# A change to a kernel

A Trainium2 kernel in raw Bass. Each change is traced through the code before it is run; then its result is given, and at the end why.

## The inputs

From the reference program:

~~~python
D_MODEL = 1024
BATCH = 1
SEQ = 512
DEPTH = 2
DEC_BATCH = 1
DEC_SEQ = 32
PAST_LEN = 256
CHUNK = 64
N_A_LAYERS = DEPTH // 2
N_B_LAYERS = DEPTH - N_A_LAYERS
CONV_CH = D_MODEL
CONV_WIDTH = 31
N_HEADS = 16
QK_NOPE = 64
QK_ROPE = 32
V_HEAD = 64
KV_LORA = 256
Q_LORA = 512
ROPE_THETA = 10000.0
QBLOCK = 128
NORM_EPS = 1e-6
ATTN_SCALE = 1.0 / math.sqrt(QK_NOPE + QK_ROPE)
kernel_name = 'yoco_conformer_conv_mla_stream_step'
_drawn_inputs = setup_inputs
def setup_inputs(seed: int = 0) -> dict:
    key = jax.random.key(seed)
    ks = jax.random.split(key, 24)
    f32 = jnp.float32
    nrm = lambda k, shape, fan: jax.random.normal(k, shape, f32) * (fan ** -0.5)
    gain = lambda k, shape: 1.0 + 0.05 * jax.random.normal(k, shape, f32)
    small = lambda k, shape: 0.02 * jax.random.normal(k, shape, f32)
    return {
        'x_prompt': jax.random.normal(ks[0], (BATCH, SEQ, D_MODEL), f32),
        'x_sample': jax.random.normal(ks[1], (DEC_BATCH, DEC_SEQ, D_MODEL), f32),
        'state_conv': jax.random.normal(ks[2], (N_A_LAYERS, DEC_BATCH, CONV_WIDTH - 1, CONV_CH), f32),
        'cache_kv_latent': jax.random.normal(ks[3], (DEC_BATCH, PAST_LEN, KV_LORA), f32),
        'cache_k_rope': jax.random.normal(ks[4], (DEC_BATCH, PAST_LEN, QK_ROPE), f32),
        'g_pre': gain(ks[5], (DEPTH, D_MODEL)),
        'g_post': gain(ks[6], (DEPTH, D_MODEL)),
        'w_a_in': nrm(ks[7], (N_A_LAYERS, D_MODEL, 3 * CONV_CH), D_MODEL),
        'w_a_dw': nrm(ks[8], (N_A_LAYERS, CONV_WIDTH, CONV_CH), CONV_WIDTH),
        'b_a_dw': small(ks[9], (N_A_LAYERS, CONV_CH)),
        'g_a_ln': gain(ks[10], (N_A_LAYERS, CONV_CH)),
        'b_a_ln': small(ks[11], (N_A_LAYERS, CONV_CH)),
        'w_a_out': nrm(ks[12], (N_A_LAYERS, CONV_CH, D_MODEL), CONV_CH),
        'g_kv_in': gain(ks[13], (D_MODEL,)),
        'w_kv_a': nrm(ks[14], (D_MODEL, KV_LORA + QK_ROPE), D_MODEL),
        'g_kv_a': gain(ks[15], (KV_LORA,)),
        'w_kv_b': nrm(ks[16], (KV_LORA, N_HEADS * (QK_NOPE + V_HEAD)), KV_LORA),
        'w_b_in': nrm(ks[17], (N_B_LAYERS, D_MODEL, Q_LORA + N_HEADS * V_HEAD), D_MODEL),
        'g_q_a': gain(ks[18], (N_B_LAYERS, Q_LORA)),
        'w_q_b': nrm(ks[19], (N_B_LAYERS, Q_LORA, N_HEADS * (QK_NOPE + QK_ROPE)), Q_LORA),
        'w_b_out': nrm(ks[20], (N_B_LAYERS, N_HEADS * V_HEAD, D_MODEL), N_HEADS * V_HEAD),
    }
def setup_inputs(seed=0):
    import zlib
    import numpy as np
    out = dict(_drawn_inputs(seed))
    spreads = {}
    factors = {}
    for name, (base, spread) in spreads.items():
        noise = np.random.default_rng([zlib.crc32(name.encode()), seed]).standard_normal(out[name].shape)
        drawn = base * np.exp(spread * noise) if base else spread * noise
        out[name] = __import__('jax').numpy.asarray(drawn.astype(out[name].dtype))
    for name, factor in factors.items():
        out[name] = (out[name] * factor).astype(out[name].dtype)
    return out
~~~

## The kernel

This version passes the check below. Parts that the changes do not touch are left out, as marked.

~~~python
from contextlib import ExitStack
import concourse.bass as bass
from concourse import mybir
F32 = mybir.dt.float32
F32R = mybir.dt.float32r
BF16 = mybir.dt.bfloat16
ALU = mybir.AluOpType
ACT = mybir.ActivationFunctionType
AX_X = mybir.AxisListType.X
P = 128
D = 1024
KD = D // P
SEQ, DEC, PAST = 512, 32, 256
T = SEQ + DEC
HB = T // 2
NB = 2
# ... lines 17 to 20 left out
HEADS, NOPE, ROPE, VH = 16, 64, 32, 64
# ... lines 22 to 25 left out
WIDTH = 31
HIST = WIDTH - 1
VCOLS = HIST + SEQ + HIST + DEC
CCOLS = VCOLS - HIST
CHUNK = 64
EPS = 1e-6
SCALE = 1.0 / float(NOPE + ROPE) ** 0.5
NEG = -1e30
MROWS = SEQ // P
# ... lines 35 to 40 stand in the diff
def tap_split(j):
# ... lines 42 to 48 stand in the diff
U_AO = U_IN + 8 * KD
# ... lines 50 to 52 left out
U_G = U_Z + 2 * KD
GU = KQ + KL
U_BO = U_G + NG * GU
UNITS = U_BO + 2 * KD
FINAL_DVE, FINAL_POOL = ((0, 1, 2, 3), (4, 5, 6, 7, 3)), ((4, 5, 6, 7), (0, 1, 2))
Y_ORDER = ((0, 4, 1, 5, 2, 3, 6, 7), (4, 0, 5, 6, 1, 7, 3, 2))
F_EVACS = 12
FSTAT_SLOTS = {13: (0, 1, 4), 14: (5,), 15: (2,)}
AO_EARLY = 3
AO_AFTER = (4, 6, 8, 9, 10)
# ... lines 63 to 66 left out
ZTASK = TASKS3.index(("z", 0, 0))
C_AT, Q_AT = 4, 6
RES_BANKS = ((6, 7, 5), (6, 7, 4))
LN_RSTD = 5
SILU_BANKS = ((6, 3), (6, 7))
O_FIRST = 3
N_IN, N_LN, N_O, N_H, N_KV, N_Q, N_F = 0, 2, (4, 6), (5, 7), 8, 9, 10
def group_task(kind, m, half=0):
    eng = {"rope": "dve", "nope": "act", "k": ("act", "dve")[half], "v": ("dve", "act")[m % 2]}[kind]
# ... lines 76 to 80 left out
QTASKS = max(i for i, t in enumerate(GTASKS) if t[0] in ("rope", "nope")) + 1
# ... lines 82 to 119 left out
    reads = [("rope", 2, 1), ("nope", m, q // 2), ("k", m, q // 3), ("v", q, 0)]
    return NTASK * g + max(n for n, t in enumerate(GTASKS) if t[:3] in reads) + 1
V_PRE0, V_PRE1, V_POST0, V_POST1 = 0, 8, 16, 24
V_DW = 32
V_BDW = V_DW + 8 * WIDTH
V_GLN, V_BLN, V_KVIN = V_BDW + 8, V_BDW + 16, V_BDW + 24
# ... lines 126 to 142 left out
def build(nc, x_t, state_t, ckv_t, ckr_t, w_in, w_ao, w_kv, w_bi, w_qb, w_kb, w_bo, vecs_d, cc_d, ss_d, krs_d,
          y_out, conv_out, c_out, kr_out):
    ctx = ExitStack()
    with ctx:
        def sem(name):
            return ctx.enter_context(nc.semaphore(name))
        def keep(name, shape, dt=F32, side="left"):
            return ctx.enter_context(nc.sbuf_tensor(name, shape, dt, side=side))
# ... lines 151 to 154 left out
        zs = keep("zs", [P, KD, T])
        rlow_hi = keep("rlow_hi", [P, 8, 512], F32R)
        rlow_lo = keep("rlow_lo", [P, 8, 512], F32R)
        stage = keep("stage", [P, STAGES, 512])
        cc = keep("cc", [P, T])
        ss = keep("ss", [P, T])
        kr = keep("kr", [P, KEYS])
# ... lines 162 to 167 stand in the diff
        negmax = keep("negmax", [P, 2, 2])
        rowmax = keep("rowmax", [P, 2, 2])
        rowsum = keep("rowsum", [P, 2, 2])
        rinv = keep("rinv", [P, 2, 2])
        sq = keep("sq", [P, 4, HB], F32, "right")
# ... lines 173 to 175 left out
        right, (y, v, sig, prod, part, ysums, state) = region(
            "right", ("y", [P, KD, T], F32), ("v", [P, 2, VCOLS], F32), ("sig", [P, T], F32),
            ("prod", [P, PRODS, CCOLS], F32), ("part", [P, 2, CCOLS], F32),
            ("ysums", [P, 2, T], F32), ("state", [P, KD, HIST], F32))
# ... lines 180 to 196 left out
        right, (fsq,) = region("right", ("fsq", [P, NB, 6, HB], F32))
# ... lines 198 to 204 left out
        eye = mean_b[:, 0:P]
        ps = ctx.enter_context(nc.psum_tensor("ps", [P, 8, 512], F32))
# ... lines 207 to 211 left out
        stage_in = [sem(f"stage_in{i}") for i in range(STAGES)]
        conv_out_done, rope_moved, krows_in, outs_done = (
            sem("conv_out_done"), sem("rope_moved"), sem("krows_in"), sem("outs_done"))
        hi_done = sem("hi_done")
        xsq_done, uhi_done = sem("xsq_done"), sem("uhi_done")
        sqrt_done = sem("sqrt_done")
        sig_done, z_evac, prod_done, ysq_done, gate_done = (
# ... lines 219 to 230 stand in the diff
        tap_done, y_ready = sem("tap_done"), sem("y_ready")
        ln_norm, yz_full = sem("ln_norm"), sem("yz_full")
        h_done, xn_full, xn_lo_dve = sem("h_done"), sem("xn_full"), sem("xn_lo_dve")
        xsum_done, xsum1_done = sem("xsum_done"), sem("xsum1_done")
        osum_done, hsum_done, qsum_done, fsum_done = sem("osum_done"), sem("hsum_done"), sem("qsum_done"), sem("fsum_done")
        kr_done, c_full, qn_full = sem("kr_done"), sem("c_full"), sem("qn_full")
        g_evac_dve, rope_done, max_done, prob_done, pt_evac_dve, att_done = (
            sem("g_evac_dve"), sem("rope_done"), sem("max_done"), sem("prob_done"), sem("pt_evac_dve"), sem("att_done"))
        oo_lo, y_done = sem("oo_lo"), sem("y_done")
        pool_self, y_done_pool = sem("pool_self"), sem("y_done_pool")
# ... lines 241 to 248 stand in the diff
            sem("scores_done"), sem("pt_done"), sem("pv_done"), sem("f_done"), sem("fstat_done"))
        def blk(b):
            return slice(b * HB, (b + 1) * HB)
# ... lines 252 to 256 left out
            return ps[:, 2 * q + b, 512 - HB:512] if b == 0 else ps[:, 2 * q + b, 0:HB]
# ... lines 258 to 263 stand in the diff
            n = unit_cols(u)
# ... lines 265 to 331 left out
        def _(sp):
# ... lines 333 to 376 left out
            for g in range(NG):
# ... lines 378 to 383 left out
                if g:
                    first = U_G + GU * (g + 1)
# ... lines 386 to 399 left out
        def _(act):
            def load_table(func):
                nc.scalar.activation(warm[:], ones[0:1, 0:1], func)
            act.wait_ge(const_set, 1)
            load_table(ACT.Sqrt)
            def xsquare(n):
# ... lines 406 to 422 stand in the diff
            hi(act, 3)
            for n in range(2 * KD):
                b, k = divmod(n, KD)
                act.wait_ge(u_full, n + 1)
                nc.scalar.activation(act_hi[:, k, blk(b)], ps[:, 6 + n % 2, 0:HB], ACT.Copy).then_inc(uhi_done, 1)
                if n < 4:
# ... lines 429 to 436 stand in the diff
                if j >= 2:
                    act.wait_ge(fold_done, folds(max(1, j - 2)))
                nc.scalar.activation(sq[:, 2 * (j % 2):2 * (j % 2) + 2, :], two(y[:, j, :]), ACT.Square).then_inc(ysq_done, 1)
            def tap_product(j, i):
# ... lines 441 to 446 left out
                nc.scalar.activation(prod[:, i % PRODS, :], v[:, j % 2, w:w + CCOLS], ACT.Copy,
                                     scale=vecs[:, V_DW + WIDTH * j + w:V_DW + WIDTH * j + w + 1]).then_inc(prod_done, 1)
# ... lines 449 to 507 left out
            load_table(ACT.Sqrt)
            for i in range(4, KD - 1):
                hi(act, U_AO + i)
            act.wait_ge(fold_done, folds(KD - 3))
# ... lines 512 to 524 stand in the diff
                nc.scalar.activation(y[:, m, blk(b)], ps[:, n % 4, 0:HB], ACT.Square).then_inc(osq_done, 1)
                nc.scalar.activation(zs[:, m, blk(b)], ps[:, n % 4, 0:HB], ACT.Copy).then_inc(o_evac, 1)
            def split_yz(n):
                b, k = divmod(n, KD)
# ... lines 529 to 536 stand in the diff
            load_table(ACT.Silu)
            hi(act, U_AO + KD + AO_EARLY - 1)
            for n in range(2 * KD):
                b, k = divmod(n, KD)
                act.wait_ge(ln_norm, n + 1)
                if n >= 2:
                    act.wait_ge(yz_full, n - 1)
                nc.scalar.activation(silu_out(n), y[:, k, blk(b)], ACT.Silu, bias=vecs[:, V_BLN + k:V_BLN + k + 1],
                                     scale=vecs[:, V_GLN + k:V_GLN + k + 1]).then_inc(ln_silu, 1)
# ... lines 546 to 563 left out
            def evac_p(p):
                kind, m, b = TASKS3[p]
                src = ps[:, p % 4, 0:HB]
# ... lines 567 to 572 left out
                elif m < KL:
                    nc.scalar.activation(y[:, m, blk(b)], src, ACT.Square).then_inc(psq_done, 1)
                    nc.scalar.activation(cf[:, m, blk(b)], src, ACT.Copy).then_inc(p_evac, 1)
                else:
                    if b:
                        act.wait_ge(kr_done, 1)
                    nc.scalar.activation(kr_ps[:], ps[0:2 * ROPE, p % 4, 0:HB], ACT.Copy).then_inc(p_evac, 1)
# ... lines 580 to 593 stand in the diff
            evac_o(13)
# ... lines 595 to 597 left out
            evac_o(14)
# ... lines 599 to 605 stand in the diff
            evac_p(1)
# ... lines 607 to 611 left out
            for i in range(KD + 4, 2 * KD - 1):
# ... lines 613 to 619 stand in the diff
            evac_p(5)
# ... lines 621 to 623 left out
            for k in range(KL):
                nc.scalar.activation(c_hi[:, k, T:KEYS], cf[:, k, T:KEYS], ACT.Copy).then_inc(c_hi_done, 1)
# ... lines 626 to 706 left out
            def evac_f(n):
# ... lines 708 to 711 left out
                nc.scalar.activation(fsq[:, b, m if m < 6 else m - 4, :], ps[:, f_bank(n), 0:HB], ACT.Square).then_inc(fsq_done, 1)
                if n < F_EVACS:
                    nc.scalar.activation(zs[:, m, blk(b)], ps[:, f_bank(n), 0:HB], ACT.Copy,
                                         scale=vecs[:, V_POST1 + m:V_POST1 + m + 1]).then_inc(f_evac, 1)
            act.wait_ge(att_done, NITEM)
            for n in range(len(O_LATE)):
# ... lines 718 to 728 stand in the diff
            def link(ins):
                self_count[0] += 1
                ins.then_inc(dve_self, 1)
# ... lines 732 to 761 stand in the diff
                nc.vector.tensor_tensor(act_lo[:, k, blk(b)], ps[:, 6 + n % 2, 0:HB], act_hi[:, k, blk(b)].bitcast(F32),
                                        ALU.subtract).then_inc(u_lo, 1)
# ... lines 764 to 774 stand in the diff
                                               scalar=vecs[:, V_PRE0 + k:V_PRE0 + k + 1],
                                               in1=stat(N_IN + b), op0=ALU.mult, op1=ALU.mult).then_inc(u_full, 1)
# ... lines 777 to 794 left out
            for j in range(KD):
# ... lines 796 to 801 left out
                for w in range(taps):
# ... lines 803 to 807 left out
                    if w == 0:
                        ins = nc.vector.tensor_scalar(dst, src, tap, vecs[:, V_BDW + j:V_BDW + j + 1], ALU.mult, ALU.add)
                    elif w == 1:
                        ins = nc.vector.tensor_scalar(dst, src, tap, None, ALU.mult)
                    else:
                        dve.wait_ge(tap_done, taps_issued - 1)
                        ins = nc.vector.scalar_tensor_tensor(out=dst, in0=src, scalar=tap, in1=dst,
# ... lines 815 to 826 left out
                ins = finish(outs, acc[0], rest)
                if last:
                    ins.then_inc(tap_done, 1)
# ... lines 830 to 832 left out
                    nc.vector.tensor_tensor(y[:, j, 0:SEQ], outs[0], ps[:, 0, 0:SEQ], ALU.add)
# ... lines 834 to 850 stand in the diff
                dve.wait_ge(gate_done, k + 1)
# ... lines 852 to 869 stand in the diff
                def scale(m):
                    dve.wait_ge(evacuated, count)
                    if m >= 3:
                        dve.wait_ge(done, KD * b + m - 2)
                    return link(nc.vector.scalar_tensor_tensor(
                        out=ps[:, RES_BANKS[b][m % 3], 0:HB], in0=zs[:, m, blk(b)], scalar=vecs[:, gain + m:gain + m + 1],
                        in1=stat(N_O[b]), op0=ALU.mult, op1=ALU.mult))
# ... lines 877 to 884 left out
            def rotate_keys(b):
# ... lines 886 to 888 left out
                dst = kr[2 * ROPE:3 * ROPE, blk(b)]
# ... lines 890 to 907 left out
            for i in range(1, 4):
# ... lines 909 to 916 stand in the diff
# ... lines 917 to 922 left out
# ... lines 923 to 933 stand in the diff
# ... lines 934 to 959 left out
# ... lines 960 to 966 stand in the diff
            variance(N_Q, pair(6), QL)
            for k in range(KL):
# ... lines 969 to 975 stand in the diff
                nc.vector.scalar_tensor_tensor(out=qa[:, k, :], in0=qa[:, k, :], scalar=vecs[:, V_QA + k:V_QA + k + 1],
                                               in1=rstd_b[:], op0=ALU.mult, op1=ALU.mult).then_inc(qn_full, 1)
            def gevac(n):
# ... lines 979 to 982 left out
                bank = task_bank(n)
                dve.wait_ge(g_done, n + 1)
                if kind == "rope":
                    src = ps[:, bank, 0:HB]
# ... lines 987 to 992 left out
                    at = link(nc.vector.tensor_tensor(rope_a[64:128, 1, :], src[0:64], ss[0:64, blk(half)], ALU.mult))
# ... lines 994 to 1068 left out
            for n, (b, k) in enumerate(O_LATE):
# ... lines 1070 to 1072 left out
            for b, more, count in ((0, 2, 4), (1, 2, 8), (0, 4, 10), (0, 2, 12)):
# ... lines 1074 to 1086 stand in the diff
                        return out, link(nc.vector.scalar_tensor_tensor(
                            out=out, in0=out, scalar=vecs[:, V_POST1 + m:V_POST1 + m + 1], in1=rstd,
                            op0=ALU.mult, op1=ALU.mult))
# ... lines 1090 to 1094 left out
                for i, m in enumerate(tiles):
                    part_of, at = following
# ... lines 1097 to 1101 left out
        def _(pool):
# ... lines 1103 to 1231 left out
            nc.gpsimd.memset(ident[:], 0.0).then_inc(pool_set, 1)
            pool.wait_ge(pool_set, 3)
            nc.gpsimd.affine_select(out=ident[:], in_=ident[:], compare_op=ALU.not_equal, fill=1.0, base=0,
                                    pattern=[[-1, P]], channel_multiplier=1).then_inc(pool_set, 1)
            for u in range(U_G + KD, UNITS):
                for k in O_EARLY_AT.get({U_BO + 4: 30, U_BO + 5: 31}.get(u), ()):
# ... lines 1238 to 1244 stand in the diff
                for i, m in enumerate(tiles):
                    nc.gpsimd.tensor_tensor(zs[:, m, blk(b)], zs[:, m, blk(b)], rstd_b[:, blk(b)],
                                            ALU.mult).then_inc(pool_self, 1)
                    if i:
                        before = tiles[i - 1]
                        pool.wait_ge(pool_self, base + i)
                        nc.gpsimd.tensor_tensor(xT[:, before, blk(b)], xT[:, before, blk(b)], zs[:, before, blk(b)],
                                                ALU.add).then_inc(y_done_pool, 1)
                pool.wait_ge(pool_self, base + len(tiles))
                nc.gpsimd.tensor_tensor(xT[:, tiles[-1], blk(b)], xT[:, tiles[-1], blk(b)], zs[:, tiles[-1], blk(b)],
# ... lines 1255 to 1269 stand in the diff
                pe.wait_ge(diag_done, PE_TAPS)
                for i in range(PE_TAPS):
                    w = LAST_DVE_TAPS + i
                    first, last = i == 0, i == PE_TAPS - 1
                    nc.tensor.matmul(ps[:, 0, 0:SEQ], diags[i], v[:, (KD - 1) % 2, w:w + SEQ], start=first, stop=last)
                    ins = nc.tensor.matmul(ps[:, 1, 0:DEC], diags[i], v[:, (KD - 1) % 2, w + SEQ + HIST:w + CCOLS],
                                           start=first, stop=last)
                ins.then_inc(ptap_done, 1)
            for j in range(KD):
                if j == 0:
                    for b in range(NB):
                        for k in range(KD):
                            if b == 0:
# ... lines 1283 to 1288 stand in the diff
                                           act_lo[:, k, blk(b)], k == 0, k == KD - 1)
                                if b and k == KD - 1:
                                    last.then_inc(mt_done, 1)
                for i in range(2 if j == 0 else 0, 3):
# ... lines 1293 to 1301 left out
                    for k in range(KD):
# ... lines 1303 to 1305 left out
                        for b in range(NB):
# ... lines 1307 to 1325 stand in the diff
                        ready(pe, units + k)
                    if fresh is not None:
# ... lines 1328 to 1335 stand in the diff
                    last = nc.tensor.matmul(ps[:, bank, 0:HB], ones[:], src[:, i, :], start=i == 0, stop=i == tiles - 1)
# ... lines 1337 to 1348 stand in the diff
                    if k == KD - 1:
                        last.then_inc(o_done, 1)
            for n in range(O_FIRST, 2 * KD):
                b, m = divmod(n, KD)
                if n >= 4:
                    pe.wait_ge(o_evac, n - 3)
# ... lines 1355 to 1361 stand in the diff
                    last = square_sums(4 + b, y[:, 0:KL, blk(b)], KL)
                last.then_inc(pstat_done, 1)
            def qstat():
                pe.wait_ge(qsum_done, 2)
                for b in range(NB):
                    last = square_sums(6 + b, y[:, KL:KL + 2, blk(b)])
                last.then_inc(pstat_done, 1)
            for p, (kind, m, b) in enumerate(TASKS3):
# ... lines 1370 to 1374 left out
                if kind == "kv" and m == KL:
# ... lines 1376 to 1378 left out
                    last.then_inc(p_done, 1)
# ... lines 1380 to 1386 stand in the diff
                if n:
                    pe.wait_ge(g_evac_act, evacs("act", n - 1))
                    pe.wait_ge(g_evac_dve, evacs("dve", n - 1))
            def gtask(n):
                g, i = divmod(n, NTASK)
                kind, m, half, _ = GTASKS[i]
                bank = task_bank(n)
# ... lines 1394 to 1494 left out
                last.then_inc(pv_done, 1)
# ... lines 1496 to 1501 stand in the diff
                               o_lo[:, k, blk(b)], k == 0, k == KD - 1)
# ... lines 1503 to 1511 left out
            for i in range(STEPS):
# ... lines 1513 to 1523 left out
                for n in tasks[1:]:
# ... lines 1525 to 1540 stand in the diff
                for n in range(2, 4):
# ... lines 1542 to 1549 left out
            for n in range(4, 2 * KD):
# ... lines 1551 to 1556 left out
                fproduct(n, range(KD)).then_inc(f_done, 1)
# ... lines 1558 to 1563 stand in the diff
    import numpy as np
# ... lines 1565 to 1570 left out
    def columns(a):
# ... lines 1572 to 1619 left out
~~~

## The check

Each version is built for the chip and then run in the instruction-level simulator with its race detector on. The run must end, and the outputs must be finite and agree with the reference within bounds. A version can fail by a data race, a semaphore race, a deadlock, NaN or inf, wrong values, a read of memory that it has not written, or a refusal by the build. The simulator fills memory that was never written with NaN and refuses most reads of bytes that still belong to an earlier tile. The race detector takes semaphore waits and drains, with what follows from them, as order. Queue order serves between TensorE's matmuls and transposes, except in the row-tile case below; on another engine it does not order a compute instruction's write after an earlier compute instruction's read, whatever the distance. It also counts as data races, when nothing orders them, two engines on one PSUM bank and 32-partition quadrant, reads included; two matmuls from different row tiles of one tiling mode into one bank and quadrant; and two Pool instructions in which different Q7 cores both read or both write the same 16 partitions, the cores being counted from each operand's start partition. A wait on an engine's compute instruction covers its earlier compute instructions. Most reads of SBUF or PSUM bytes last written under another tensor's name are refused, padding included.

## Change 1, to the kernel above

~~~diff
--- before.py
+++ after.py
@@ -35,6 +35,9 @@
 QK = NOPE + ROPE + MROWS
 STAGES = 5
 RING = 16
+TOKENS = ((0, 91), (91, 91), (182, 90))
+ROWS = TOKENS[0][1]
+SELS = 4 * len(TOKENS)
 POOL_TAPS = 7
 PADDS = POOL_TAPS - 1
 LAST_DVE_TAPS, PE_TAPS = 10, 13
@@ -42,7 +45,8 @@
     return (LAST_DVE_TAPS, LAST_DVE_TAPS + PE_TAPS) if j == KD - 1 else (WIDTH - POOL_TAPS, WIDTH - POOL_TAPS)
 PRODS = 4
 GLU_AHEAD = (0, 3, 6, 6, 6, 6, 15)
-YMEAN, YSQ = (7, 4), (0, 1)
+YSUMS = 7
+YMEAN = ((7, 16), (4, 0))
 def folds(j):
     return 2 * j
 U_IN = 0
@@ -162,6 +166,11 @@
         vecs = keep("vecs", [P, NVEC])
         ones = keep("ones", [P, P])
         warm = keep("warm", [1, 1])
+        sel = keep("sel", [P, 2 * SELS - 1])
+        tmean = keep("tmean", [P, NB, len(TOKENS)])
+        tsquare = keep("tsquare", [P, NB, len(TOKENS)])
+        tvar = keep("tvar", [P, N_F + NB, len(TOKENS)])
+        trstd = keep("trstd", [P, N_F + NB, len(TOKENS)])
         mean_b = keep("mean_b", [P, T])
         rstd_b = keep("rstd_b", [P, T])
         var_b = keep("var_b", [P, T])
@@ -219,12 +228,13 @@
             sem("sig_done"), sem("z_evac"), sem("prod_done"), sem("ysq_done"), sem("gate_done"))
         state_put, fold_done = sem("state_put"), sem("fold_done")
         diag_done = sem("diag_done")
-        ln_silu, yz_hi, msq_done = sem("ln_silu"), sem("yz_hi"), sem("msq_done")
+        ln_silu, yz_hi = sem("ln_silu"), sem("yz_hi")
         o_evac, osq_done, hsq_done, xn_hi = sem("o_evac"), sem("osq_done"), sem("hsq_done"), sem("xn_hi")
         p_evac, psq_done, c_hi_done, qn_hi_done = sem("p_evac"), sem("psq_done"), sem("c_hi_done"), sem("qn_hi_done")
         g_evac_act, exp_done, pt_evac_act = sem("g_evac_act"), sem("exp_done"), sem("pt_evac_act")
         oe_hi, oe_lo = sem("oe_hi"), sem("oe_lo")
         oo_hi, f_evac, fsq_done = sem("oo_hi"), sem("f_evac"), sem("fsq_done")
+        rstd_copied = sem("rstd_copied")
         const_set, dve_self, var_done, rstd_done = sem("const_set"), sem("dve_self"), sem("var_done"), sem("rstd_done")
         scaled = sem("scaled")
         u_full, u_lo = sem("u_full"), sem("u_lo")
@@ -241,8 +251,10 @@
         mask_set = sem("mask_set")
         pool_set, lo_done, v_done, padd_done = sem("pool_set"), sem("lo_done"), sem("v_done"), sem("padd_done")
         yz_lo, xn_lo, c_lo_done, qn_lo_done = sem("yz_lo"), sem("xn_lo"), sem("c_lo_done"), sem("qn_lo_done")
-        xstat_done, mt_done, ystat_done, ymean_done, o_done, ostat_done, hstat_done = (
-            sem("xstat_done"), sem("mt_done"), sem("ystat_done"), sem("ymean_done"), sem("o_done"), sem("ostat_done"), sem("hstat_done"))
+        xstat_done, mt_done, ystat_done, o_done, ostat_done, hstat_done = (
+            sem("xstat_done"), sem("mt_done"), sem("ystat_done"), sem("o_done"), sem("ostat_done"), sem("hstat_done"))
+        tmean_done, xrstd_put, ymean_put, yrstd_put, orstd_put, hrstd_put, frstd_put = (
+            sem("tmean_done"), sem("xrstd_put"), sem("ymean_put"), sem("yrstd_put"), sem("orstd_put"), sem("hrstd_put"), sem("frstd_put"))
         ptap_done = sem("ptap_done")
         p_done, pstat_done, g_done = sem("p_done"), sem("pstat_done"), sem("g_done")
         scores_done, pt_done, pv_done, f_done, fstat_done = (
@@ -258,6 +270,11 @@
         def silu_out(n):
             b, k = divmod(n, KD)
             return ps[:, SILU_BANKS[b][k % 2], 0:HB]
+        def one_at(c, n):
+            return sel[:, SELS - 1 - c:SELS - 1 - c + n]
+        def ymean(b):
+            bank, first = YMEAN[b]
+            return ps[:, bank, first:first + HB]
         def two(ap):
             return ap.rearrange("p (b t) -> p b t", b=NB)
         def slot(u):
@@ -406,17 +423,19 @@
                 b, i = divmod(n, KD // 2)
                 act.wait_ge(x_in[n // 2], 16)
                 nc.scalar.activation(y[:, 2 * i:2 * i + 2, blk(b)], xT[:, 2 * i:2 * i + 2, blk(b)], ACT.Square).then_inc(xsq_done, 1)
-            def sqrt_of(n, b=None):
-                s = slice(0, T) if b is None else blk(b)
+            def sqrt_of(n):
                 act.wait_ge(var_done, n + 1)
-                nc.scalar.activation(var_b[:, s], var_b[:, s], ACT.Sqrt).then_inc(sqrt_done, 1)
+                nc.scalar.activation(var_b[:], var_b[:], ACT.Sqrt).then_inc(sqrt_done, 1)
+            def token_sqrt(n):
+                act.wait_ge(var_done, n + 1)
+                nc.scalar.activation(tvar[0:ROWS, n, :], tvar[0:ROWS, n, :], ACT.Sqrt).then_inc(sqrt_done, 1)
             for n in range(4):
                 xsquare(n)
             hi(act, 0)
             hi(act, 1)
             xsquare(4)
             xsquare(5)
-            sqrt_of(N_IN, 0)
+            token_sqrt(N_IN)
             xsquare(6)
             xsquare(7)
             hi(act, 2)
@@ -429,8 +448,8 @@
                     hi(act, 4 + n)
                 if n >= KD:
                     hi(act, n)
-                if n == 6:
-                    sqrt_of(N_IN + 1, 1)
+                if n == 5:
+                    token_sqrt(N_IN + 1)
                     load_table(ACT.Sigmoid)
             def ysquare(j):
                 act.wait_ge(y_ready, j + 1)
@@ -512,13 +531,8 @@
             act.wait_ge(y_ready, KD)
             for b in range(NB):
                 nc.scalar.activation(sq[:, 2 + b, :], y[:, KD - 1, blk(b)], ACT.Square).then_inc(ysq_done, 1)
-            def mean_square(b):
-                act.wait_ge(ymean_done, b + 1)
-                nc.scalar.activation(rstd_b[:, blk(b)], ps[:, YMEAN[b], 0:HB], ACT.Square, scale=1.0 / D).then_inc(msq_done, 1)
-            mean_square(0)
             hi(act, U_AO + KD - 1)
             evac_z(KD - 1)
-            mean_square(1)
             def evac_o(n):
                 b, m = divmod(n, KD)
                 act.wait_ge(o_done, n + 1)
@@ -529,8 +543,7 @@
                 act.wait_ge(yz_full, n + 1)
                 nc.scalar.activation(act_hi[:, k, blk(b)], y[:, k, blk(b)], ACT.Copy).then_inc(yz_hi, 1)
             for b in range(NB):
-                act.wait_ge(var_done, N_LN + b + 1)
-                nc.scalar.activation(var_b[:, blk(b)], ps[:, YSQ[b], 0:HB], ACT.Sqrt).then_inc(sqrt_done, 1)
+                token_sqrt(N_LN + b)
                 if b == 0:
                     for i in range(AO_EARLY - 1):
                         hi(act, U_AO + KD + i)
@@ -580,14 +593,14 @@
             load_table(ACT.Sqrt)
             for n in range(4, 8):
                 evac_o(n)
-            sqrt_of(N_O[0], 0)
+            token_sqrt(N_O[0])
             for n, tiles in ((8, ()), (9, (0, 1, 2)), (10, (3, 4, 5, 6)), (11, (7,))):
                 evac_o(n)
                 for i in tiles:
                     hsquare(i)
             for u in range(U_KV, U_KV + 5):
                 hi(act, u)
-            sqrt_of(N_H[0], 0)
+            token_sqrt(N_H[0])
             evac_o(12)
             for u in range(U_KV + 5, U_KV + 7):
                 hi(act, u)
@@ -599,7 +612,7 @@
             evac_o(15)
             for u in range(U_Q, U_Q + 4):
                 hi(act, u)
-            sqrt_of(N_O[1], 1)
+            token_sqrt(N_O[1])
             evac_p(0)
             for u in range(U_Q + 4, U_Q + 6):
                 hi(act, u)
@@ -613,7 +626,7 @@
                 hsquare(i)
             evac_p(3)
             hsquare(2 * KD - 1)
-            sqrt_of(N_H[1], 1)
+            token_sqrt(N_H[1])
             evac_p(4)
             for i in range(KD, KD + 4):
                 xn_split(i)
@@ -718,11 +731,17 @@
                 oo_split(n)
             for i in range(KD):
                 hi(act, U_BO + KD + i)
+            def rstd_copy(b):
+                act.wait_ge(frstd_put, b + 1)
+                nc.scalar.activation(rstd_b[:, blk(b)], ps[:, 4 + b, 0:HB], ACT.Copy).then_inc(rstd_copied, 1)
             for n in range(2 * KD):
                 evac_f(n)
                 if n == 12:
-                    sqrt_of(N_F, 0)
-            sqrt_of(N_F + 1, 1)
+                    token_sqrt(N_F)
+                if n == 13:
+                    rstd_copy(0)
+            token_sqrt(N_F + 1)
+            rstd_copy(1)
         @block.vector
         def _(dve):
             self_count = [0]
@@ -732,30 +751,36 @@
                 return self_count[0]
             nc.vector.memset(v[:, :, 0:HIST], 0.0)
             nc.vector.memset(ones[:], 1.0).then_inc(const_set, 1)
+            nc.vector.memset(sel[:], 0.0).then_inc(const_set, 1)
+            dve.wait_ge(const_set, 2)
+            nc.vector.memset(sel[:, SELS - 1:SELS], 1.0).then_inc(const_set, 1)
             def fold(sums, more, got, count, done, after=0):
                 dve.wait_ge(got, count)
                 if after:
                     dve.wait_ge(done, after)
                 nc.vector.tensor_tensor(sums, sums, more, ALU.add).then_inc(done, 1)
-            def variance(n, src, count, b=None):
-                s = slice(0, T) if b is None else blk(b)
-                dst = var_b[:, s] if b is not None else two(var_b[:])
-                nc.vector.tensor_scalar(dst, src, 1.0 / count, EPS, ALU.mult, ALU.add).then_inc(var_done, 1)
+            def variance(n, src, count):
+                nc.vector.tensor_scalar(two(var_b[:]), src, 1.0 / count, EPS, ALU.mult, ALU.add).then_inc(var_done, 1)
+            def token_variance(n, bank):
+                nc.vector.tensor_scalar(tvar[0:ROWS, n, :], ps[0:ROWS, bank, 0:len(TOKENS)], 1.0 / D, EPS,
+                                        ALU.mult, ALU.add).then_inc(var_done, 1)
             def stat(n):
                 bank = {N_IN: 4, N_IN + 1: 5, N_LN: LN_RSTD, N_LN + 1: LN_RSTD, N_O[0]: 4, N_O[1]: 5,
                         N_H[0]: 4, N_H[1]: 5}[n]
                 return ps[:, bank, 0:HB]
-            def inverse(n, dst=None, b=None):
-                s = slice(0, T) if b is None else blk(b)
+            def inverse(n):
                 dve.wait_ge(sqrt_done, n + 1)
-                nc.vector.reciprocal(dst[:, s] if dst is not None else stat(n), var_b[:, s]).then_inc(rstd_done, 1)
+                nc.vector.reciprocal(rstd_b[:], var_b[:]).then_inc(rstd_done, 1)
                 dve.wait_ge(rstd_done, n + 1)
+            def token_inverse(n):
+                dve.wait_ge(sqrt_done, n + 1)
+                nc.vector.reciprocal(trstd[0:ROWS, n, :], tvar[0:ROWS, n, :]).then_inc(rstd_done, 1)
             for i in range(1, 4):
                 fold(y[:, 0:2, blk(0)], y[:, 2 * i:2 * i + 2, blk(0)], xsq_done, i + 1, xsum_done, i - 1 if i > 1 else 0)
             fold(y[:, 0, blk(0)], y[:, 1, blk(0)], xsq_done, 4, xsum_done, 3)
             dve.wait_ge(xstat_done, 1)
-            variance(N_IN, ps[:, 4, 0:HB], D, 0)
-            inverse(N_IN, None, 0)
+            token_variance(N_IN, 4)
+            token_inverse(N_IN)
             def u_split(n):
                 b, k = divmod(n, KD)
                 dve.wait_ge(uhi_done, n + 1)
@@ -764,11 +789,13 @@
             dve.wait_ge(vecs_in, 16)
             for n in range(2 * KD):
                 b, k = divmod(n, KD)
-                if n == 5:
+                if n == 4:
                     dve.wait_ge(xstat_done, 2)
-                    variance(N_IN + 1, ps[:, 5, 0:HB], D, 1)
-                if n == KD:
-                    inverse(N_IN + 1, None, 1)
+                    token_variance(N_IN + 1, 5)
+                if n == 6:
+                    token_inverse(N_IN + 1)
+                if k == 0:
+                    dve.wait_ge(xrstd_put, b + 1)
                 if n >= 2:
                     dve.wait_ge(u_lo, n - 1)
                 nc.vector.scalar_tensor_tensor(out=ps[:, 6 + n % 2, 0:HB], in0=xT[:, k, blk(b)],
@@ -834,17 +861,22 @@
                     ins = nc.vector.tensor_tensor(y[:, j, SEQ:T], outs[1], ps[:, 1, 0:DEC], ALU.add)
                 ins.then_inc(y_ready, 1)
             def moments(b):
-                sums = ps[:, YSQ[b], 0:HB]
-                dve.wait_ge(msq_done, b + 1)
+                c, w = 2 * len(TOKENS) * b, len(TOKENS)
+                sums, squares = ps[0:ROWS, YSUMS, c:c + w], ps[0:ROWS, YSUMS, c + w:c + 2 * w]
+                mean, square, var = tmean[0:ROWS, b, :], tsquare[0:ROWS, b, :], tvar[0:ROWS, N_LN + b, :]
                 dve.wait_ge(ystat_done, b + 1)
-                n = link(nc.vector.scalar_tensor_tensor(out=sums, in0=sums, scalar=1.0 / D, in1=rstd_b[:, blk(b)],
+                nc.vector.tensor_scalar(mean, sums, -1.0 / D, None, ALU.mult).then_inc(tmean_done, 1)
+                dve.wait_ge(tmean_done, b + 1)
+                n = link(nc.vector.tensor_tensor(square, mean, mean, ALU.mult))
+                dve.wait_ge(dve_self, n)
+                n = link(nc.vector.scalar_tensor_tensor(out=var, in0=squares, scalar=1.0 / D, in1=square,
                                                         op0=ALU.mult, op1=ALU.subtract))
                 dve.wait_ge(dve_self, n)
-                nc.vector.tensor_scalar(sums, sums, 0.0, EPS, ALU.max, ALU.add).then_inc(var_done, 1)
+                nc.vector.tensor_scalar(var, var, 0.0, EPS, ALU.max, ALU.add).then_inc(var_done, 1)
             def centre(n):
                 b, k = divmod(n, KD)
-                return link(nc.vector.scalar_tensor_tensor(out=y[:, k, blk(b)], in0=ps[:, YMEAN[b], 0:HB], scalar=-1.0 / D,
-                                                           in1=y[:, k, blk(b)], op0=ALU.mult, op1=ALU.add))
+                dve.wait_ge(ymean_put, b + 1)
+                return link(nc.vector.tensor_tensor(y[:, k, blk(b)], ymean(b), y[:, k, blk(b)], ALU.add))
             def gate(n):
                 b, k = divmod(n, KD)
                 dve.wait_ge(ln_silu, n + 1)
@@ -852,18 +884,21 @@
                 nc.vector.tensor_tensor(y[:, k, blk(b)], silu_out(n), zs[:, k, blk(b)], ALU.mult).then_inc(yz_full, 1)
             moments(0)
             moments(1)
-            inverse(N_LN, None, 0)
+            token_inverse(N_LN)
             centred = centre(0)
             for n in range(2 * KD):
                 b, k = divmod(n, KD)
                 following = centre(n + 1) if n + 1 < 2 * KD else 0
+                if n == 0:
+                    token_inverse(N_LN + 1)
                 if n == KD:
-                    dve.wait_ge(ln_norm, KD)
-                    inverse(N_LN + 1, None, 1)
+                    gate(n - 1)
+                if k == 0:
+                    dve.wait_ge(yrstd_put, b + 1)
                 dve.wait_ge(dve_self, centred)
                 nc.vector.tensor_tensor(y[:, k, blk(b)], y[:, k, blk(b)], stat(N_LN + b), ALU.mult).then_inc(ln_norm, 1)
                 centred = following
-                if n >= 1:
+                if n >= 1 and n != KD:
                     gate(n - 1)
             gate(2 * KD - 1)
             def residual(b, gain, evacuated, count, done, between=None):
@@ -909,8 +944,9 @@
                 ofold(0, i)
             for b in range(NB):
                 dve.wait_ge(ostat_done, b + 1)
-                variance(N_O[b], ps[:, 4 + b, 0:HB], D, b)
-                inverse(N_O[b], None, b)
+                token_variance(N_O[b], 4 + b)
+                token_inverse(N_O[b])
+                dve.wait_ge(orstd_put, b + 1)
                 def between(m, b=b):
                     if m == 5:
                         hfold(b, 1)
@@ -923,11 +959,13 @@
                 if b == 0:
                     ofold(1, 1)
                 dve.wait_ge(hstat_done, b + 1)
-                variance(N_H[b], ps[:, 6 + b, 0:HB], D, b)
+                token_variance(N_H[b], 6 + b)
                 if b == 0:
                     scale_unit(dve, U_KV + 5)
+                token_inverse(N_H[b])
+                if b == 0:
                     scale_unit(dve, U_KV + 6)
-                inverse(N_H[b], None, b)
+                dve.wait_ge(hrstd_put, b + 1)
                 dve.wait_ge(h_done, KD * (b + 1))
                 for m in range(KD):
                     nc.vector.tensor_tensor(zs[:, m, blk(b)], stat(N_H[b]), xT[:, m, blk(b)], ALU.mult).then_inc(xn_full, 1)
@@ -960,7 +998,7 @@
             dve.wait_ge(kr_done, 2)
             dve.wait_ge(pstat_done, 1)
             variance(N_KV, pair(4), LORA)
-            inverse(N_KV, rstd_b)
+            inverse(N_KV)
             for u in range(U_Z + KD + 4, U_Z + KD + 5):
                 scale_unit(dve, u)
             dve.wait_ge(pstat_done, 2)
@@ -969,7 +1007,7 @@
                 nc.vector.scalar_tensor_tensor(out=cf[:, k, 0:T], in0=cf[:, k, 0:T], scalar=vecs[:, V_KVA + k:V_KVA + k + 1],
                                                in1=rstd_b[:], op0=ALU.mult, op1=ALU.mult).then_inc(c_full, 1)
             dve.wait_ge(c_full, KL)
-            inverse(N_Q, rstd_b)
+            inverse(N_Q)
             for u in range(U_Z + KD + 5, U_G):
                 scale_unit(dve, u)
             for k in range(KQ):
@@ -1074,13 +1112,14 @@
                 fold(fsq[:, b, 0:2, :], fsq[:, b, more:more + 2, :], fsq_done, count, fsum_done, {10: 1, 12: 3}.get(count, 0))
             for b in range(NB):
                 dve.wait_ge(fstat_done, b + 1)
-                variance(N_F + b, ps[:, 4 + b, 0:HB], D, b)
-                inverse(N_F + b, rstd_b, b)
+                token_variance(N_F + b, 4 + b)
+                token_inverse(N_F + b)
+                dve.wait_ge(frstd_put, b + 1)
                 dve.wait_ge(f_evac, F_EVACS)
                 tiles = FINAL_DVE[b]
                 def scale(i, b=b, tiles=tiles):
                     m = tiles[i]
-                    rstd = rstd_b[:, blk(b)]
+                    rstd = ps[:, 4 + b, 0:HB]
                     if b and m >= 4:
                         dve.wait_ge(fsq_done, 2 * KD)
                         out = ps[:, m - 4, 0:HB]
@@ -1238,7 +1277,7 @@
                     rest(zs[:, k, blk(0)], o_hi[:, k, blk(0)], o_lo[:, k, blk(0)], k + 1, oe_lo, oe_hi)
                 lo(pool, u)
             for b in range(NB):
-                pool.wait_ge(rstd_done, N_F + b + 1)
+                pool.wait_ge(rstd_copied, b + 1)
                 pool.wait_ge(f_evac, F_EVACS)
                 tiles = FINAL_POOL[b]
                 base = len(FINAL_POOL[0]) * b
@@ -1255,15 +1294,26 @@
                                         ALU.add).then_inc(y_done_pool, 1)
         @block.tensor
         def _(pe):
-            def sums(bank, src, k, done=None):
-                ins = nc.tensor.matmul(ps[:, bank, 0:HB], ones[:], src, start=k == 0, stop=k == KD - 1)
-                if done is not None:
-                    ins.then_inc(done, 1)
-            pe.wait_ge(const_set, 1)
+            def token_sums(bank, c, width, src, first, last):
+                for i, (at, n) in enumerate(TOKENS):
+                    ins = nc.tensor.matmul(ps[0:n, bank, c:c + width], src[:, at:at + n], one_at(i, width),
+                                           start=first and i == 0, stop=last and i == len(TOKENS) - 1)
+                return ins
+            def spread(dst, columns):
+                for i, (at, n) in enumerate(TOKENS):
+                    ins = nc.tensor.matmul(dst[:, at:at + n], columns[0:n, i:i + 1].to_broadcast([n, P]), eye[0:n, 0:n],
+                                           start=True, stop=True)
+                return ins
+            def rstd_spread(n, bank, done):
+                pe.wait_ge(rstd_done, n + 1)
+                spread(ps[:, bank, 0:HB], trstd[:, n, :]).then_inc(done, 1)
+            pe.wait_ge(const_set, 3)
             def xstat(b):
                 pe.wait_ge(xsum1_done if b else xsum_done, 4)
-                nc.tensor.matmul(ps[:, 4 + b, 0:HB], ones[:], y[:, 0, blk(b)], start=True, stop=True).then_inc(xstat_done, 1)
+                token_sums(4 + b, 0, len(TOKENS), y[:, 0, blk(b)], True, True).then_inc(xstat_done, 1)
             xstat(0)
+            pe.wait_ge(pool_set, 2)
+            rstd_spread(N_IN, 4, xrstd_put)
             def last_taps():
                 pe.wait_ge(v_done, KD)
                 pe.wait_ge(state_put, KD)
@@ -1283,6 +1333,8 @@
                                 ready(pe, k)
                                 if k == 2:
                                     xstat(1)
+                                if k == KD - 1:
+                                    rstd_spread(N_IN + 1, 5, xrstd_put)
                             pe.wait_ge(u_lo, KD * b + k + 1)
                             for t in range(2):
                                 last = mm3(half_of(t, b), cols(slot(k), P * t), act_hi[:, k, blk(b)],
@@ -1307,19 +1359,33 @@
                             last = mm3(half_of(t % 2, b), w, act_hi[:, k, blk(b)], act_lo[:, k, blk(b)],
                                        k == 0, k == KD - 1)
                     last.then_inc(mt_done, 1)
-            def ysum(out, src, first):
-                return nc.tensor.matmul(out, ones[:], src, start=first, stop=not first)
+            w = len(TOKENS)
+            both = 2 * NB * w
+            def ysum(src, b, squares, first=False):
+                c = 2 * w * b + w * squares
+                for i, (at, n) in enumerate(TOKENS):
+                    ins = nc.tensor.matmul(ps[0:n, YSUMS, 0:both], src[:, at:at + n], one_at(c + i, both),
+                                           start=first and i == 0, stop=False)
+                return ins
+            def ylast(src, b, squares):
+                for i, (at, n) in enumerate(TOKENS):
+                    ins = nc.tensor.matmul(ps[0:n, YSUMS, 2 * w * b:2 * w * b + 2 * w], src[:, at:at + n],
+                                           one_at(w * squares + i, 2 * w), start=False,
+                                           stop=bool(b and squares and i == w - 1))
+                return ins
             pe.wait_ge(fold_done, folds(KD - 2))
-            ysum(ps[:, YMEAN[0], 0:HB], ysums[:, 0, blk(0)], True)
+            for b in range(NB):
+                for squares in range(2):
+                    ysum(ysums[:, squares, blk(b)], b, squares, b == squares == 0)
             pe.wait_ge(y_ready, KD)
             for b in range(NB):
-                mean, squares = ps[:, YMEAN[b], 0:HB], ps[:, YSQ[b], 0:HB]
-                if b:
-                    ysum(mean, ysums[:, 0, blk(b)], True)
-                ysum(mean, y[:, KD - 1, blk(b)], False).then_inc(ymean_done, 1)
-                ysum(squares, ysums[:, 1, blk(b)], True)
+                ylast(y[:, KD - 1, blk(b)], b, 0)
                 pe.wait_ge(ysq_done, KD + b)
-                ysum(squares, sq[:, 2 + b, :], False).then_inc(ystat_done, 1)
+                ylast(sq[:, 2 + b, :], b, 1).then_inc(ystat_done, 1)
+            for b in range(NB):
+                pe.wait_ge(tmean_done, b + 1)
+                spread(ymean(b), tmean[:, b, :]).then_inc(ymean_put, 1)
+            rstd_spread(N_LN, LN_RSTD, yrstd_put)
             def product(bank, units, m, b, kts, stats=None, fresh=None):
                 for k in kts:
                     if m == 0 and b == 0:
@@ -1328,8 +1394,8 @@
                         fresh(k)
                     last = mm3(ps[:, bank, 0:HB], cols(slot(units + k), P * m), act_hi[:, k, blk(b)],
                                act_lo[:, k, blk(b)], k == 0, k == KD - 1)
-                    if stats is not None and k == KD // 2 - 1:
-                        stats()
+                    if stats is not None and k in stats:
+                        stats[k]()
                 return last
             def square_sums(bank, src, tiles=2):
                 for i in range(tiles):
@@ -1337,12 +1403,22 @@
                 return last
             def ostat(b):
                 pe.wait_ge(osum_done, 3 * (b + 1))
-                square_sums(4 + b, y[:, 0:2, blk(b)]).then_inc(ostat_done, 1)
+                token_sums(4 + b, 0, len(TOKENS), y[:, 0, blk(b)], True, False)
+                token_sums(4 + b, 0, len(TOKENS), y[:, 1, blk(b)], False, True).then_inc(ostat_done, 1)
             def hstat(b):
                 pe.wait_ge(hsum_done, 3 * (b + 1))
-                square_sums(6 + b, y[:, 0:2, blk(b)]).then_inc(hstat_done, 1)
+                token_sums(6 + b, 0, len(TOKENS), y[:, 0, blk(b)], True, False)
+                token_sums(6 + b, 0, len(TOKENS), y[:, 1, blk(b)], False, True).then_inc(hstat_done, 1)
+            def ospread(b):
+                rstd_spread(N_O[b], 4 + b, orstd_put)
+            def hspread(b):
+                rstd_spread(N_H[b], 4 + b, hrstd_put)
+            MID, END = KD // 2 - 1, KD - 1
             pe.wait_ge(z_evac, KD)
             for k in range(KD):
+                if k == KD - 2:
+                    pe.wait_ge(ln_norm, KD)
+                    rstd_spread(N_LN + 1, LN_RSTD, yrstd_put)
                 pe.wait_ge(yz_lo, k + 1)
                 for m in range(O_FIRST):
                     last = product(m, U_AO, m, 0, [k])
@@ -1355,7 +1431,8 @@
                 if n == KD:
                     pe.wait_ge(yz_lo, 2 * KD)
                 product(n % 4, U_AO + 8 * (m // 4), m % 4, b, range(KD),
-                        {KD: lambda: ostat(0), KD + 4: lambda: hstat(0)}.get(n)).then_inc(o_done, 1)
+                        {KD: {MID: lambda: ostat(0), END: lambda: ospread(0)},
+                         KD + 4: {MID: lambda: hstat(0), END: lambda: hspread(0)}}.get(n)).then_inc(o_done, 1)
             def cstat():
                 pe.wait_ge(psq_done, 2 * KL + KQ)
                 for b in range(NB):
@@ -1380,7 +1457,8 @@
                     continue
                 def xn_ready(k, b=b):
                     pe.wait_ge(xn_lo_dve if k % 2 else xn_lo, KD // 2 * b + k // 2 + 1)
-                stats = {0: lambda: ostat(1), 4: lambda: hstat(1), 10: lambda: cstat(), ZTASK: lambda: qstat()}.get(p)
+                stats = {0: {MID: lambda: ostat(1), END: lambda: ospread(1)}, 4: {MID: lambda: hstat(1), END: lambda: hspread(1)},
+                         10: {MID: cstat}, ZTASK: {MID: qstat}}.get(p)
                 product(p % 4, units, col, b, range(KD), stats,
                         xn_ready if (kind, m) == ("kv", 0) else None).then_inc(p_done, 1)
             def wait_evacs(n):
@@ -1496,6 +1574,8 @@
             def fproduct(n, kts):
                 m, b = FTASKS[n]
                 for k in kts:
+                    if n == 13 and k == KD // 2:
+                        rstd_spread(N_F, 4, frstd_put)
                     if n in FSTAT_SLOTS and k == KD // 2:
                         fstat1(FSTAT_SLOTS[n])
                     last = mm3(ps[:, f_bank(n), 0:HB], cols(slot(U_BO + 8 * (m // 4) + k), P * (m % 4)), o_hi[:, k, blk(b)],
@@ -1525,16 +1605,15 @@
                     gtask(n)
             def fstat0():
                 pe.wait_ge(fsum_done, 4)
-                for i in range(2):
-                    last = nc.tensor.matmul(ps[:, 4, 0:HB], ones[:], fsq[:, 0, i, :], start=i == 0, stop=i == 1)
-                last.then_inc(fstat_done, 1)
+                token_sums(4, 0, len(TOKENS), fsq[:, 0, 0, :], True, False)
+                token_sums(4, 0, len(TOKENS), fsq[:, 0, 1, :], False, True).then_inc(fstat_done, 1)
             def fstat1(slots, last=False):
                 for i in slots:
                     if i < 2:
                         pe.wait_ge(fsum_done, 2)
                     else:
                         pe.wait_ge(fsq_done, {4: 13, 5: 14, 2: 15, 3: 16}[i])
-                    ins = nc.tensor.matmul(ps[:, 5, 0:HB], ones[:], fsq[:, 1, i, :], start=i == 0, stop=last)
+                    ins = token_sums(5, 0, len(TOKENS), fsq[:, 1, i, :], i == 0, last)
                 return ins
             pe.wait_ge(att_done, NITEM - 1)
             for k in range(O_EARLY):
@@ -1558,6 +1637,7 @@
                 if n == 12:
                     fstat0()
             fstat1((3,), True).then_inc(fstat_done, 1)
+            rstd_spread(N_F + 1, 5, frstd_put)
 def kernel(x_prompt, x_sample, state_conv, cache_kv_latent, cache_k_rope,
            g_pre, g_post, w_a_in, w_a_dw, b_a_dw, g_a_ln, b_a_ln, w_a_out,
            g_kv_in, w_kv_a, g_kv_a, w_kv_b, w_b_in, g_q_a, w_q_b, w_b_out):
~~~

### Trace

**1. The diff in order.**
- Constants: `TOKENS` (91, 91, 90 columns), `ROWS` 91, `SELS` 12. `YSUMS` is bank 7. `YMEAN` is bank 7 from column 16 and bank 4 from column 0.
- SBUF: `sel`, `tmean`, `tsquare`, `tvar`, `trstd`.
- Semaphores: `msq_done` and `ymean_done` go; `tmean_done`, `rstd_copied` and five `*_put` come in.
- Helpers: `one_at`, `ymean`.
- ACT: `token_sqrt`; `mean_square` removed; `rstd_copy` reads banks 4 and 5.
- DVE: `sel` memsets, `token_variance`, `token_inverse`, new `moments`, `centre`, gate order, residual waits, final scale reading PSUM.
- Pool: final wait becomes `rstd_copied`.
- PE: `token_sums`, `spread`, `rstd_spread`, `ysum`/`ylast`, `stats` as a dict, final spreads.

**2. Selector arithmetic.** `one_at(c, n)` is `sel[:, 11 - c:11 - c + n]`, and the single one sits at column 11, so result column c receives the sum. The largest c is 6 + 3 + 2 = 11. With width 12 and c = 0 the slice ends at 23, which is the tensor's width of 2·12 − 1. The memset of column 11 waits `const_set` 2, and PE waits 3. This is in bounds and written before it is read.

**3. Row sums.** Do the three matmuls of `token_sums` accumulate properly? Only i = 0 starts the group, and each writes all `width` columns, adding zero outside column i. The third has 90 rows, so row 90 of column 2 keeps the zeros left by the first two. `tvar[0:91]` is therefore written throughout and finite. The `spread` reads `columns[0:n, i:i+1]`, n rows, and `eye[0:n, 0:n]`; the product gives value t in column t on all 128 partitions. `eye` is part of `mean_b`; its filling is in left-out lines, though `pool.wait_ge(pool_set, 2)` comes before the first use.

**4. First norm, b = 0 and 1.** PE writes bank 4, `xstat_done` 1. DVE reads it, `var_done` 1; ACT takes the root, `sqrt_done` 1; DVE sets `rstd_done` 1; PE then overwrites bank 4 and raises `xrstd_put`. The chain is closed at each link. For b = 1, DVE computes the variance at n = 4, ACT takes the root after its n = 5 copy (`u_full` 6, issued by DVE at n = 5), and DVE inverts at n = 6. PE spreads at k = 7 before waiting for `u_lo` 8, and DVE at n = 8 waits `xrstd_put` 2. There is no cycle among these lines.

**5. Layer-norm sums, PE side.** The four `ysum` calls open one group in bank 7, columns 0 to 11, partitions 0 to 90. Then the loop runs: b = 0 does `ylast(y[:, KD - 1, blk(b)], b, 0)`, waits `ysq_done` 8, and `ylast(sq[:, 2 + b, :], b, 1).then_inc(ystat_done, 1)` makes it 1. Next, b = 1 issues `ylast(y[:, KD - 1, blk(b)], b, 0)` with no wait in front, writing bank 7, columns 6 to 11.

**6. Same moment on DVE.** `moments(0)` waits `dve.wait_ge(ystat_done, b + 1)`, so 1, and reads `sums = ps[0:ROWS, 7, 0:3]`. Is there anything that puts this read after PE's b = 1 matmuls? `ystat_done` 1 fires before them. PE's only later wait there is `ysq_done` 9, an ACT increment independent of DVE's read. ACT's two squares depend on `y_ready`, not on `moments`. Thus a TensorE write and a VectorE read touch bank 7, quadrants 0 to 2, unordered. Disjoint columns do not help: the Trainium skill's page on PSUM says the collision is by bank and quadrant and occurs at disjoint columns too. The old code kept the halves in different banks (7 and 4, 0 and 1).

**7. A second pair in the same place.** After `ylast`, PE waits `tmean_done` 1 and spreads `ymean(0)` into bank 7, columns 16 to 287, all partitions. DVE raises `tmean_done` 1 with its first instruction of `moments(0)`. Its later instruction `scalar_tensor_tensor(out=var, in0=squares, ...)` reads bank 7, columns 3 to 5, only after `dve_self`. PE does not wait for it. `moments(1)` also reads bank 7, columns 6 to 11, against that same spread. Again no line closes it: `ymean_put` orders only the later `centre`.

**8. Rest of the layer norm.** `token_inverse(N_LN + 1)` at n = 0 waits `sqrt_done` 4, which ACT gives from `var_done` 4 before its Silu loop. The second spread to bank 5 waits `ln_norm` 8, covering DVE's reads of the first half. DVE at n = 8 runs `gate(7)` before waiting for `yrstd_put` 2, so `yz_full` 8 is issued. PE's spread at k = 6 needs `yz_lo` 6, `ln_norm` 8 and `rstd_done` 4. ACT's Silu into bank 7 at n = 9 waits `ln_norm` 10, which covers `centre(7)`. No deadlock shows here.

**9. Residual statistics.** `ostat(0)` is at k = 3 and `ospread(0)` at k = 7 of task 8; the spread waits for `rstd_done`, which follows DVE's reading of bank 4. `hspread(0)` rewrites bank 4, and its `rstd_done` follows, on DVE's queue, the `residual` instructions; the wait `hstat_done` precedes it. DVE's residual reads of bank 4 come before `token_inverse`, and a wait on an engine's compute instruction covers its earlier compute instructions. This is ordered.

**10. Final norm.** ACT's `rstd_copy(0)` waits `frstd_put` 1 and reads `ps[:, 4, 0:HB]`. DVE waits `frstd_put` 1 and `f_evac` 12, and scales with `rstd = ps[:, 4 + b, 0:HB]`. `f_evac` 12 is raised at n = 11, before ACT's copy after n = 13. The printed lines give DVE no wait on `rstd_copied`; that semaphore is Pool's. Two engines read one bank and quadrant with no order, and the check counts reads. Bank 5 repeats it for b = 1.

**11. Weighing.** The arithmetic, bounds and wait chains examined hold. The earliest fault is bank 7 in `moments(0)` against `ylast` for b = 1 and `spread(ymean(0))`: this lack of order exists on every schedule. The bank 4 and 5 reads at the end are a further fault of the same kind. Values would probably be right otherwise. The forecast is a data race, met first in bank 7.

Verdict before the run: it fails with a data race (chance of passing: 4 in 100).

### Result

The version was refused by the build.

~~~text
AssertionError: scalar_tensor_tensor: in0 and in1 cannot both be in PSUM; an instruction reads at most one non-scalar input from PSUM (copy one to SBUF first)
  line 1692, in kernel: build(nc, *args)
  line 745, in build: @block.vector
  line 1133, in _: following = scale(0)
  line 1126, in scale: return out, link(nc.vector.scalar_tensor_tensor(
~~~

## Trying a fix

The build refuses `scalar_tensor_tensor`, called by `scale` (line 1126) from `following = scale(0)` (line 1133), because `in0` and `in1` are both PSUM. For b = 1, `FINAL_DVE[1]` starts with m = 4, so `out`, also `in0`, is `ps[:, 0, 0:HB]`. The change made `rstd`, `in1`, `ps[:, 4 + b, 0:HB]`. A repair must give an SBUF operand: ACT already copies it to `rstd_b` and raises `rstd_copied`. Waiting for that also removes step 10's unordered reads, which a special case for m >= 4 would leave. Steps 6 and 7 hold as well. `moments` must wait for both `ystat_done` counts, and PE must hold its mean spreads until `var_done` 4, behind every bank 7 read.

~~~diff
--- before.py
+++ after.py
@@ -865,5 +865,5 @@
                 sums, squares = ps[0:ROWS, YSUMS, c:c + w], ps[0:ROWS, YSUMS, c + w:c + 2 * w]
                 mean, square, var = tmean[0:ROWS, b, :], tsquare[0:ROWS, b, :], tvar[0:ROWS, N_LN + b, :]
-                dve.wait_ge(ystat_done, b + 1)
+                dve.wait_ge(ystat_done, NB)
                 nc.vector.tensor_scalar(mean, sums, -1.0 / D, None, ALU.mult).then_inc(tmean_done, 1)
                 dve.wait_ge(tmean_done, b + 1)
@@ -1115,10 +1115,10 @@
                 token_variance(N_F + b, 4 + b)
                 token_inverse(N_F + b)
-                dve.wait_ge(frstd_put, b + 1)
+                dve.wait_ge(rstd_copied, b + 1)
                 dve.wait_ge(f_evac, F_EVACS)
                 tiles = FINAL_DVE[b]
                 def scale(i, b=b, tiles=tiles):
                     m = tiles[i]
-                    rstd = ps[:, 4 + b, 0:HB]
+                    rstd = rstd_b[:, blk(b)]
                     if b and m >= 4:
                         dve.wait_ge(fsq_done, 2 * KD)
@@ -1383,4 +1383,5 @@
                 pe.wait_ge(ysq_done, KD + b)
                 ylast(sq[:, 2 + b, :], b, 1).then_inc(ystat_done, 1)
+            pe.wait_ge(var_done, N_LN + NB)
             for b in range(NB):
                 pe.wait_ge(tmean_done, b + 1)
~~~

Each final scale now has at most one PSUM input and follows ACT's copy, which does not wait for that scale in the printed lines. Both `ystat_done` increments precede DVE's bank 7 reads, and `var_done` 4 ends `moments(1)` before PE spreads. DVE reaches 4 without PE's spreads, so no cycle appears. The build stopped early, so bank reuse in left-out lines or the partly stopped matmul group may still show a second fault. A pass is more likely than not. Chance of passing: 77 in 100.

The patched version passed the check.

The run confirms that the patched version builds and passes; it was not run on a chip. The patch cures the refusal for the check. It gives up the direct PSUM read of `rstd`, and the overlap of `moments` with PE's b = 1 sums and `spread(ymean(0))`. No run tested the bank 7 hunks alone. "Every bank 7 read" should say the reads in `moments`: `centre` reads bank 7 after `ymean_put`.

## Why change 1 failed

The rule is in the message and on the Trainium skill's PSUM page: a VectorE instruction takes at most one tensor input from PSUM. The passing kernel had the same `in0=out` in the branch `if b and m >= 4`; `rstd_b[:, blk(b)]`, in SBUF, protected it.

On a chip. The build refuses this version, so no program exists and nothing reaches a chip.

The trace in hindsight. Step 10 missed the fault, though the unordered reads that it names are there in the lines. It quoted `rstd = ps[:, 4 + b, 0:HB]` and asked only who else reads the bank; it never put the new operand beside `in0=out`. The diff's context prints `out = ps[:, m - 4, 0:HB]`, and the kernel's listing prints the call with both operands.

Step 11 then forecast a data race, which was the wrong kind of failure, and said that arithmetic, bounds and wait chains hold, with no operand check; a refusal by the build precedes any race report. Two slips did not bear on the verdict: step 1 counts five `*_put` semaphores where the diff adds six, and step 3 quotes `pool.wait_ge(pool_set, 2)` where the diff has `pe.wait_ge(pool_set, 2)`.

The bank 7 race of steps 6 and 7 and the bank 4 and 5 race of step 10 were never reported by a run, because the failing version did not build. Their printed lines support them. The patched version orders the bank 7 accesses by `ystat_done` and `var_done`, and takes DVE's final reads of `rstd` from `rstd_b` behind `rstd_copied`; it ran without a race report.

To carry over. When a change moves an operand of a VectorE instruction from SBUF to PSUM, evaluate the other tensor input on every branch that chooses it, since at most one may lie in PSUM. Do this before forecasting a race report, which needs a kernel that builds.
